# A change to a kernel

A Trainium2 kernel in raw Bass for eight cores. Each change is traced through the code before it is run; then its result is given, and at the end why.

## The inputs

From the reference program:

~~~python
D_MODEL = 1024
BATCH = 1
SEQ = 2048
DEPTH = 1
N_MEM = 256
GLA_HEADS = 4
GLA_DK = D_MODEL // 16
GLA_DV = D_MODEL // 8
GLA_RANK = 16
GLA_GATE_NORM = 16.0
GLA_CHUNK = 64
SB_HEADS = 4
SB_DH = D_MODEL // 16
SB_BLOCK = 128
SB_GROUPS = 8
MEM_HEADS = 4
MEM_DH = D_MODEL // 16
GLA_QK_W = GLA_HEADS * GLA_DK
GLA_V_W = GLA_HEADS * GLA_DV
SB_W = SB_HEADS * SB_DH
MEM_W = MEM_HEADS * MEM_DH
D_MIX = GLA_V_W + SB_W + MEM_W
SPLIT_NAMES = ("gla_q", "gla_k", "gla_v", "gla_gate", "gla_alpha",
               "sb_q", "sb_k", "sb_v", "sb_gate", "mem_q", "mem_gate")
SPLIT_SIZES = (GLA_QK_W, GLA_QK_W, GLA_V_W, GLA_V_W, GLA_RANK,
               SB_W, SB_W, SB_W, SB_W, MEM_W, MEM_W)
D_IN = 3088
ALPHA = (2.0 * DEPTH) ** 0.25
BETA = (8.0 * DEPTH) ** -0.25
LN_EPS = 1e-5
RMS_EPS = 1e-6
kernel_name = "gla_stickbreaking_memxattn_deepnorm_hybrid"
_drawn_inputs = setup_inputs
def setup_inputs(seed: int = 0) -> dict:
    key = jax.random.key(seed)
    ks = jax.random.split(key, 10)
    x = jax.random.normal(ks[0], (BATCH, SEQ, D_MODEL), jnp.float32)
    mem = jax.random.normal(ks[1], (BATCH, N_MEM, D_MODEL), jnp.float32)
    col_scale = np.full((D_IN,), D_MODEL ** -0.5, np.float32)
    off = 0
    for name, n in zip(SPLIT_NAMES, SPLIT_SIZES):
        if name in ("gla_v", "sb_v"):
            col_scale[off:off + n] *= BETA
        off += n
    w_in = jax.random.normal(ks[2], (DEPTH, D_MODEL, D_IN), jnp.float32) * jnp.asarray(col_scale)
    w_alpha2 = jax.random.normal(ks[3], (DEPTH, GLA_RANK, GLA_QK_W), jnp.float32) * GLA_RANK ** -0.5
    b_alpha = 0.1 * jax.random.normal(ks[4], (DEPTH, GLA_QK_W), jnp.float32)
    gla_norm_w = 1.0 + 0.02 * jax.random.normal(ks[5], (DEPTH, GLA_DV), jnp.float32)
    mkv_scale = np.concatenate([np.full((MEM_W,), D_MODEL ** -0.5, np.float32),
                                np.full((MEM_W,), D_MODEL ** -0.5 * BETA, np.float32)])
    w_mem_kv = jax.random.normal(ks[6], (DEPTH, D_MODEL, 2 * MEM_W), jnp.float32) * jnp.asarray(mkv_scale)
    w_out = jax.random.normal(ks[7], (DEPTH, D_MIX, D_MODEL), jnp.float32) * (D_MIX ** -0.5 * BETA)
    ln_g = 1.0 + 0.02 * jax.random.normal(ks[8], (DEPTH, D_MODEL), jnp.float32)
    ln_b = 0.02 * jax.random.normal(ks[9], (DEPTH, D_MODEL), jnp.float32)
    return {"x": x, "mem": mem, "w_in": w_in, "w_alpha2": w_alpha2, "b_alpha": b_alpha,
            "gla_norm_w": gla_norm_w, "w_mem_kv": w_mem_kv, "w_out": w_out,
            "ln_g": ln_g, "ln_b": ln_b}
def setup_inputs(seed=0):
    import zlib
    import numpy as np
    out = dict(_drawn_inputs(seed))
    spreads = {}
    factors = {'mem': 6.657,
     'b_alpha': 6.255,
     'gla_norm_w': 43.02,
     'w_mem_kv': 5.744,
     'ln_g': 8.984,
     'ln_b': 8.555}
    for name, (base, spread) in spreads.items():
        noise = np.random.default_rng([zlib.crc32(name.encode()), seed]).standard_normal(out[name].shape)
        drawn = base * np.exp(spread * noise) if base else spread * noise
        out[name] = __import__('jax').numpy.asarray(drawn.astype(out[name].dtype))
    for name, factor in factors.items():
        out[name] = (out[name] * factor).astype(out[name].dtype)
    return out
~~~

## The kernel

This version passes the check below. Parts that the changes do not touch are left out, as marked.

~~~python
import concourse.bass as bass
from concourse import mybir
from concourse.alu_op_type import AluOpType as ALU
from contextlib import ExitStack
F32 = mybir.dt.float32
F32R = mybir.dt.float32r
I32 = mybir.dt.int32
AX = mybir.AxisListType
ACT = mybir.ActivationFunctionType
CORES = 8
P = 128
T = 2048
D = 1024
KC = D // P
OWN = T // CORES
TILES = OWN // P
NPAIR = T // OWN
NPRE = NPAIR - 1
BANK = 512
N_MEM = 256
GLA_H, DK, DV, RANK = 4, 64, 128, 16
SB_H, DH = 4, 64
# ... lines 23 to 26 left out
HW = SB_H * DH
SCALE = DH ** -0.5
# ... lines 29 to 52 left out
def project_own(nc, ins, ident, later, ones, x_hi, x_lo, x_raw, wk, wvka, q_both, gate, gv, qs, att, kd, end_decay, mem_out, o_sb, state, scratch, units_ps, k_ps):
# ... lines 54 to 57 left out
    unit_at = {name: n for n, name in enumerate(UNITS)}
    item_at = {name: n for n, name in enumerate(ITEMS)}
# ... lines 60 to 63 left out
    dram |= {name: ins["w_own"][n] for n, name in enumerate(D_COLS)}
    dram |= {f"gq{n}": dram["gq"][:, n * D:(n + 1) * D] for n in range(2)}
    dram |= {"gv0": ins["w_gv"][0]} | {f"wvka{n}": ins["w_vka"][n] for n in range(2)}
    LOADS = ["x", "gk", "gq", *ITEMS[ITEMS.index("mq"):]]
    RS = 3
    NB = 2
    with ExitStack() as ctx:
        sb = lambda n, s, d=F32: ctx.enter_context(nc.sbuf_tensor(n, s, d))
        sem = lambda n: ctx.enter_context(nc.semaphore(n))
# ... lines 73 to 83 left out
        logit, soft = o_sb[:, 0:PAIRS, :], o_sb[:, PAIRS:2 * PAIRS, :]
# ... lines 85 to 93 left out
        bank = ctx.enter_context(nc.psum_tensor("own_bank", [P, 5, BANK], F32))
# ... lines 95 to 120 left out
        def act_count(name):
            return BY_ACT.index(name) + 1
        def taken(name):
            if name in TAKEN_BY_ACT:
                return evacuated_act, TAKEN_BY_ACT.index(name) + 1
            return evacuated, TAKEN_BY_DVE.index(name) + 1
        def flat(x):
            return x.rearrange("p k t -> p (k t)")
        def places(name):
# ... lines 130 to 134 left out
            n = "ab".index(at[1])
# ... lines 136 to 140 left out
        def parts(name):
# ... lines 142 to 144 left out
            if name[:-1] in PIECES:
                unit_, n = name[:-1], int(name[-1])
                size = 2 * D // PIECES[unit_]
                raw = quarter_raw(n)[:, D // 2:] if unit_ == "gk" else raw_of(LOADS.index(unit_))[:, n * size:(n + 1) * size]
                return [raw, *(words[:, n * size:(n + 1) * size] for words in places(unit_))]
            raw = raw_of(LOADS.index(name))
# ... lines 151 to 160 left out
        def x_quarter(q, *xs):
            ks = slice(q * KC // XQ, (q + 1) * KC // XQ)
# ... lines 163 to 170 left out
        def head_rows(h):
            return slice(h % 2 * DK, h % 2 * DK + DK)
        @block.sync
        def _(sp):
# ... lines 175 to 180 left out
            for n, name in list(enumerate(LOADS))[RS:]:
# ... lines 182 to 190 left out
        def _(pool):
            nc.gpsimd.memset(places("ga")[0][:, 0:KC * P].bitcast(F32), 0.0).then_inc(pads_set, 1)
            pool.wait_ge(pads_set, 1)
            for pad in mq_pad:
                for half in range(2):
                    rows = slice((1 - half) * DH, (2 - half) * DH)
                    nc.gpsimd.memset(pad[rows, half::2, :].bitcast(F32), 0.0).then_inc(pads_set, 1)
# ... lines 198 to 208 left out
            for l, c in enumerate(LEVELS):
                for n, (base, sign) in enumerate(((0, 1), (c - 1, -1))):
# ... lines 211 to 220 left out
        def _(act):
            load_table(nc, EXP_LN_SET)
            def round_item(name):
# ... lines 224 to 230 left out
                else:
                    n = LOADS.index("gq" if name == "gq1" else name)
# ... lines 233 to 237 left out
                raw, hi, _ = parts(name)
                nc.scalar.activation(hi, raw, ACT.Copy).then_inc(rounded, 1)
            def take(name):
                act.wait_ge(acc_ready, unit_at[name] + 1)
                acc = of_unit(name)
                if name in TAKEN_BY_ACT:
                    if name == "vm":
                        last = nc.scalar.activation(vm, acc, ACT.Copy)
                    elif name == "gv0":
                        last = nc.scalar.activation(gv[:, :, 0:2 * P], acc, ACT.Copy)
                    else:
                        for a in range(2):
                            last = nc.scalar.activation(qk[:, :, W + a * P:W + (a + 1) * P],
                                                        acc[:, a, :].rearrange("p (s t) -> p s t", t=P), ACT.Copy)
                    last.then_inc(evacuated_act, 1)
                    return
                if name == "km":
                    last = nc.scalar.activation(km[0], acc, ACT.Copy)
                else:
                    to = q_both if name == "sq" else mq_pad[0]
                    for half in range(2):
                        rows = slice(half * DH, (half + 1) * DH)
                        last = nc.scalar.activation(to[rows, half::2, :], acc[rows], ACT.Copy)
# ... lines 261 to 269 left out
            def take_g(s):
                act.wait_ge(summed, PAIRS * (s + 1))
                nc.scalar.activation(fac[:, s, FROM_START, :].rearrange("p (a t) -> p a t", t=P),
                                     gsum[:, :, s * P:(s + 1) * P], ACT.Copy, scale=1.0 / GATE_NORM).then_inc(g_copied, 1)
# ... lines 274 to 285 left out
            def copy_probs(s):
# ... lines 287 to 289 left out
                nc.scalar.activation(probsT[:, :, :].rearrange("p (b j) t -> p b j t", b=2),
                                     wide_ps.rearrange("p b (j t) -> p b j t", t=P), ACT.Copy
                                     ).then_inc(pt_done, 1)
            def spread_queries(s):
# ... lines 294 to 298 left out
                for l, c in enumerate(LEVELS):
                    for half in range(2):
                        rows = slice(half * DK, (half + 1) * DK)
                        last = nc.scalar.activation(
                            spread[rows, l, :, half, :].rearrange("p a (b r) -> p a b r", r=c),
                            fac[rows, s, l, :].rearrange("p (a b u r) -> p a b u r", a=PAIRS, u=2, r=c)[:, :, :, 1, :], ACT.Copy)
                    if l % 2 or l == NL - 1:
                        last.then_inc(spread_done, 1)
            for q in range(XQ):
                act.wait_ge(x_loaded[q], 16)
                (hi,), raw = x_quarter(q, x_hi)
                nc.scalar.activation(hi, raw, ACT.Copy).then_inc(x_rounded, 1)
# ... lines 311 to 338 left out
            nc.scalar.activation(kd[:, :], kd_ps, ACT.Copy).then_inc(natural, 1)
# ... lines 340 to 346 left out
        def _(dve):
# ... lines 348 to 351 left out
            def take(name):
# ... lines 353 to 357 left out
                if name in ("sq", "mq"):
                    hi, lo = (q_both, q_both) if name == "sq" else mq_pad
                    for half in range(2):
                        rows = slice(half * DH, (half + 1) * DH)
                        to = slice((1 - half) * DH, (2 - half) * DH) if name == "sq" else rows
                        last = nc.vector.tensor_tensor(lo[to, half::2, :], acc[rows], hi[rows, half::2, :].bitcast(F32),
# ... lines 364 to 379 left out
            def take_memory(s):
# ... lines 381 to 384 left out
                nc.vector.tensor_tensor(mem_out[:, s, :].rearrange("p (h d) -> p h d", d=DH),
                                        mo_ps[:, s, :].rearrange("p (h d) -> p h d", d=DH),
                                        inverse[:, s, :].rearrange("p (h a) -> p h a", a=1).to_broadcast([P, MEM_H, DH]),
# ... lines 388 to 391 left out
            def multiply(s):
                dve.wait_ge(fac_done, s + 1)
                dve.wait_ge(*taken("gq"))
                for l, c in enumerate(LEVELS):
# ... lines 396 to 434 left out
            for a in range(PAIRS):
                last = nc.vector.tensor_scalar(logit[:, a, :], logit_ps[:, a * OWN:(a + 1) * OWN], b2[:, a:a + 1], None, ALU.add)
# ... lines 437 to 443 left out
            for s in range(TILES):
                for a in range(PAIRS):
                    cols = slice(s * P, (s + 1) * P)
                    nc.vector.tensor_tensor_scan(gsum[:, a, cols], unit[:, :], soft[:, a, cols], 0.0, ALU.mult, ALU.add
# ... lines 448 to 473 left out
        def _(pe):
            def run(name, between=(), later_on=()):
# ... lines 476 to 491 left out
                elif name == "gk":
                    for q in range(XQ):
                        pe.wait_ge(x_split, q + 1)
                        pe.wait_ge(*split_done(f"gk{q}"))
                        for a, n in ((a, n) for a in range(2) for n in range(KC // XQ)):
                            k, at_ = q * KC // XQ + n, (q * 2 + a) * KC // XQ + n
                            ws = (w[:, at_ * P:(at_ + 1) * P] for w in (whi, wlo))
                            for i, (w, x) in enumerate(three_passes(*ws, x_hi[:, at, k], x_lo[:, at, k])):
                                last = nc.tensor.matmul(acc[:, a * OWN:(a + 1) * OWN], w, x, start=(k == 0 and a == 0 and i == 0),
                                                        stop=(k == KC - 1 and a == 1 and i == 2), skip_group_check=True)
                elif name in ("vm", "gv0", "sv"):
                    for i in range(2):
# ... lines 504 to 506 left out
                        for k in range(KC):
# ... lines 508 to 511 left out
                            for n, (w, x) in enumerate(three_passes(*ws, x_hi[:, at, k], x_lo[:, at, k])):
                                last = nc.tensor.matmul(acc[:, i * 2 * P:(i + 1) * 2 * P], x[:, i * P:(i + 1) * P], w,
                                                        start=(k == 0 and n == 0), stop=(k == KC - 1 and n == 2))
                else:
                    for a in range(2):
# ... lines 517 to 521 left out
                        for k in range(KC):
# ... lines 523 to 526 left out
                            for n, (w, x) in enumerate(three_passes(*ws, x_hi[:, at, k], x_lo[:, at, k])):
# ... lines 528 to 537 left out
            def scores(s):
# ... lines 539 to 541 left out
                for h in range(MEM_H):
                    out_ = wide_ps[:, h // 2, h % 2 * N_MEM:(h % 2 + 1) * N_MEM]
                    q = [m[:, h, s * P:(s + 1) * P] for m in mq_pad]
                    for n, (a, b) in enumerate(three_passes(*q, km[0][:, h // 2, :], km[1][:, h // 2, :])):
# ... lines 546 to 554 left out
            def memory_output(s):
# ... lines 556 to 558 left out
                for j in range(MEM_H * MB):
                    h, b = j // MB, j % MB
                    last = nc.tensor.matmul(mo_ps[:, s, h * DH:(h + 1) * DH], probsT[:, j, :], vm[:, b, h * DH:(h + 1) * DH],
                                            start=(b == 0), stop=(b == MB - 1))
                last.then_inc(mo_ready, 1)
            def level_bank(s, b):
                pe.wait_ge(spread_done, 4 * s + b + 1)
                if 4 * s + b >= 2:
                    before, of = divmod(4 * s + b - 2, 4)
                    pe.wait_ge(overlaid, before * (NL + 1) + min(2 * of + 2, NL))
                for l in range(2 * b, min(2 * b + 2, NL)):
                    for a in range(PAIRS):
                        at = (l % 2) * W + a * P
                        last = nc.tensor.matmul(lev_ps(b)[:, at:at + P], fac[:, s, l, a * P:(a + 1) * P],
                                                spread[:, l, a, :, :].rearrange("p h r -> p (h r)"), start=True, stop=True)
                last.then_inc(lev_ready, 1)
            def keys_queries(s):
                if s:
                    pe.wait_ge(overlaid, s * (NL + 1))
                for odd in range(2):
                    if odd:
                        pe.wait_ge(even_done, s + 1)
                    for h in range(odd, GLA_H, 2):
                        rows, a = head_rows(h), h // 2
                        last = nc.tensor.matmul(kq_ps[:, h * P:(h + 1) * P], qk[rows, s, a * P:(a + 1) * P],
                                                qk[rows, s, W + a * P:W + (a + 1) * P], start=True, stop=True)
                    last.then_inc(kq_ready if odd else even_done, 1)
            def turn_keys():
                pe.wait_ge(made, 5)
                pe.wait_ge(m_done, 1)
                for a in range(PAIRS):
                    last = nc.tensor.transpose(kd_ps[:, a * P:(a + 1) * P], fac[:, 0, TO_END, a * P:(a + 1) * P], ident[:])
                last.then_inc(turned, 1)
            run("gk")
            run("ga")
            run("gq", [logits])
            run("mq")
            run("sq")
            run("gv0")
            run("km")
            run("vm")
            run("sv", [lambda: scores(0)])
            level_bank(0, 0)
            level_bank(0, 1)
            turn_probs(0)
            keys_queries(0)
            turn_keys()
            scores(1)
            level_bank(0, 2)
            level_bank(0, 3)
            level_bank(1, 0)
            level_bank(1, 1)
            memory_output(0)
            run("sk", [lambda: level_bank(1, 2), lambda: level_bank(1, 3)], [lambda: turn_probs(1), lambda: keys_queries(1)])
            memory_output(1)
def stick_prefix(nc, ins, x_hi, x_lo, x_raw, wk, wvka, q_both, v_ps, kt_ps, ident, k_all, ga_all, o_sb, gate, w2_raw, w2, low_0, k_ps):
    NUNIT = NPAIR * SB_H
    SIG, PROD = 2, 3
    RS = 2
# ... lines 618 to 623 stand in the diff
        ps = lambda n, s: ctx.enter_context(nc.psum_tensor(n, s, F32))
        sem = lambda n: ctx.enter_context(nc.semaphore(n))
        k_both, k_lo = (sb(n, [P, 2, SB_H, OWN], F32R) for n in ("k_both", "k_lo"))
        v_both = sb("v_both", [P, 2, 2, SB_H, 2, DH], F32R)
        beta = sb("beta", [P, SIG, TILES, OWN])
        keep = sb("keep", [P, SIG, TILES, OWN])
        prod = sb("prod", [P, PROD, TILES, OWN + 1])
        carry = sb("carry", [P, SB_H, TILES])
        wT = [sb(f"wT_{part}", [P, 2, 2, TILES, P], F32R) for part in ("hi", "lo")]
        zs, tb, ob = ps("zs", [P, 2, BANK]), ps("tb", [P, BANK]), ps("ob", [P, SB_H, OWN])
        loaded = [sem(f"pre_loaded{s}") for s in range(RS)]
        gw_rounded, gw_split, gate_ready, gate_sig, gate_taken = (sem(n) for n in (
            "gw_rounded", "gw_split", "gate_ready", "gate_sig", "gate_taken"))
        x_rounded, x_split = sem("pre_x_rounded"), sem("pre_x_split")
        kt_ready, kt_rounded, kt_taken = sem("kt_ready"), sem("kt_rounded"), sem("kt_taken")
        k_copied, k_padded = sem("k_copied"), sem("k_padded")
        v_ready, v_rounded, v_taken = sem("v_ready"), sem("v_rounded"), sem("v_taken")
        k_ready, k_taken = sem("k_ready"), sem("k_taken")
        z_ready, sig_done, masked = sem("z_ready"), sem("sig_done"), sem("masked")
        scanned, carried, w_done, w_turned = sem("scanned"), sem("carried"), sem("w_done"), sem("w_turned")
        wt_rounded, wt_done, av_done, o_moved = sem("wt_rounded"), sem("wt_done"), sem("av_done"), sem("o_moved")
        w2_loaded, w2_rounded, w2_split = sem("w2_loaded"), sem("w2_rounded"), sem("w2_split")
        low_set, low_turned, low_rounded, low_done = (sem(n) for n in (
            "low_0_set", "low_0_turned", "low_0_rounded", "low_0_done"))
        block = ctx.enter_context(nc.Block())
        HEAD_ROWS = [(slice(half * DH, (half + 1) * DH), slice(half, None, 2)) for half in range(2)]
        QUARTERS = SB_H
        def near_x():
            raw = x_raw[:, (NPRE + NG + 1) % RS, 0:2 * D].rearrange("p (i d) -> p i d", d=D)
            return raw, x_hi[:, 0].rearrange("p k t -> p (k t)").rearrange("p (i d) -> p i d", d=D)
        def load_done(n):
            return loaded[n % RS], (n // RS + (n % RS > 0)) * 16
        def quarter(j, h):
            ks = slice(h * KC // QUARTERS, (h + 1) * KC // QUARTERS)
            raw = x_raw[:, (j - 1) % RS, 0:2 * D].rearrange("p (k t) -> p k t", t=OWN)
            return raw[:, ks], x_hi[:, j % 2, ks], x_lo[:, j % 2, ks]
        def gate_weights(g):
            raw = x_raw[:, (NPRE + g) % RS, 0:2 * D]
            if g == 0:
                return raw, *(x[:, (LAST - 1) % 2].rearrange("p k t -> p (k t)") for x in (x_hi, x_lo))
            if g in (1, V1):
                return raw, *(w[:, :, :, :].rearrange("p a k c -> p (a k c)") for w in wk)
            flat = (w[:, :, :].rearrange("p k c -> p (k c)") for w in wvka)
            return raw, *(w[:, (g - 2) * 2 * D:(g - 1) * 2 * D] for w in flat)
        def gate_bank(g):
            return (kt_ps, v_ps)[g % 2][:, :].rearrange("p (a s t) -> p a s t", a=2, s=TILES)
        def gate_view(g):
            return gate[:, :, 2 * g:2 * g + 2, :].rearrange("p s a t -> p a s t")
        @block.sync
        def _(sp):
            for n in range(1, NPRE + NG + 2):
                if RS < n < NPRE + RS:
                    sp.wait_ge(x_split, QUARTERS * (n - RS))
                elif n >= NPRE + RS:
                    sp.wait_ge(gw_split, n - NPRE - RS + 1)
                if n < NPRE:
                    src = ins["xT"][n].rearrange("p k t -> p (k t)")
                elif n < NPRE + NG:
                    src = ins["w_gate"][n - NPRE]
# ... lines 683 to 689 left out
            sp.wait_ge(*load_done(NPRE + NG + 1))
        @block.gpsimd
        def _(pool):
            for (_, heads), (others, _) in zip(HEAD_ROWS, HEAD_ROWS[::-1]):
                nc.gpsimd.memset(k_lo[others, :, heads, :].bitcast(F32), 0.0).then_inc(k_padded, 1)
            pool.wait_ge(k_padded, 2)
            nc.gpsimd.memset(low_0[:, :].bitcast(F32), 1.0).then_inc(low_set, 1)
            for n in range(SB_H):
                pool.wait_ge(sig_done, n + 1)
                for t in range(TILES):
                    for buf, fill in ((beta, 0.0), (keep, 1.0)):
                        part = buf[:, n % SIG, t, :]
                        last = nc.gpsimd.affine_select(out=part, in_=part, compare_op=ALU.is_gt, fill=fill, base=t * P,
                                                       pattern=[[-1, OWN]], channel_multiplier=1)
                last.then_inc(masked, 1)
            pool.wait_ge(low_set, 1)
        @block.scalar
        def _(act):
            def round_x(j, h):
                act.wait_ge(*load_done(j - 1))
                if j > 2:
                    act.wait_ge(k_ready, 2 * (j - 2))
                raw, hi, _ = quarter(j, h)
                nc.scalar.activation(hi, raw, ACT.Copy).then_inc(x_rounded, 1)
            def sigmoids(n):
                act.wait_ge(z_ready, n + 1)
                if n >= SIG:
                    act.wait_ge(w_done, n - SIG + 1)
                s = n % SIG
                z = zs[:, n % 2, :].rearrange("p (t k) -> p t k", t=TILES)
                nc.scalar.activation(beta[:, s], z, ACT.Sigmoid, scale=SCALE)
                nc.scalar.activation(keep[:, s], z, ACT.Sigmoid, scale=-SCALE).then_inc(sig_done, 1)
            def round_keys(j):
                if j:
                    act.wait_ge(kt_ready, j)
                if j >= 2:
                    act.wait_ge(z_ready, SB_H * (j - 1))
                for rows, heads in HEAD_ROWS:
                    last = nc.scalar.activation(k_both[rows, j % 2, heads, :], kt_ps[rows, :].rearrange("p (a t) -> p a t", a=2), ACT.Copy)
                last.then_inc(kt_rounded, 1)
            def round_values(j):
                if j:
                    act.wait_ge(v_ready, j)
                if j >= 2:
                    act.wait_ge(av_done, SB_H * (j - 1))
                nc.scalar.activation(v_both[:, j % 2, :, :, 0, :], v_ps[:, :].rearrange("p (i h d) -> p i h d", i=2, d=DH),
                                     ACT.Copy).then_inc(v_rounded, 1)
            def take_gla(j, i):
                act.wait_ge(k_ready, 2 * (j - 1) + i + 1)
                nc.scalar.activation(k_all[:, j - 1, i, :], k_ps[:, 0:HW], ACT.Copy)
                nc.scalar.activation(ga_all[:, j - 1, i, :], k_ps[:, HW:HW + RANK], ACT.Copy).then_inc(k_taken, 1)
            def round_wT(n):
                act.wait_ge(w_turned, n + 1)
                if n >= 2:
                    act.wait_ge(av_done, n - 1)
                nc.scalar.activation(wT[0][:, n % 2], tb[:, :].rearrange("p (i t q) -> p i t q", i=2, t=TILES), ACT.Copy
                                     ).then_inc(wt_rounded, 1)
            def round_gate_weights(g):
                n = NPRE + g
                act.wait_ge(*load_done(n))
                act.wait_ge(*((k_ready, 2 * (NPRE - 1)), (kt_ready, NPRE), (k_ready, 2 * NPRE), (k_ready, 2 * NPRE),
                              (gate_ready, 2))[g])
# ... lines 752 to 759 stand in the diff
                    last = nc.scalar.activation(gate_view(g)[:, a], gate_bank(g)[:, a], ACT.Sigmoid)
                last.then_inc(gate_sig, 1)
            round_keys(0)
            sigmoids(0)
            round_values(0)
            sigmoids(1)
            for n in range(NUNIT):
                j, h = divmod(n, SB_H)
                if n + 2 < NUNIT:
                    sigmoids(n + 2)
                if h == 0 and j >= 1:
                    take_gla(j, 1)
                if h == 1 and j + 1 < NPAIR:
                    round_keys(j + 1)
                if h == 2 and j + 1 < NPAIR:
                    take_gla(j + 1, 0)
                if j == LAST and 0 < h < NG:
                    gate_sigmoid(h - 1)
                if n == NUNIT - 1:
                    act.wait_ge(*load_done(NPRE + NG + 1))
                    act.wait_ge(gate_ready, 1)
# ... lines 781 to 786 stand in the diff
                    act.wait_ge(w2_loaded, 16)
                    nc.scalar.activation(w2[:, :], w2_raw[:, :], ACT.Copy).then_inc(w2_rounded, 1)
                if (j, h) == (LAST, 1):
                    act.wait_ge(low_set, 1)
                    act.wait_ge(low_turned, 1)
                    for rows in (slice(0, RANK), slice(HALF, HALF + RANK)):
                        last = nc.scalar.activation(low_0[rows, :], k_ps[0:RANK, :], ACT.Copy)
                    last.then_inc(low_rounded, 1)
                if j + 2 < NPAIR:
                    round_x(j + 2, h)
                if h == 3 and j + 1 < NPAIR:
                    round_values(j + 1)
# ... lines 799 to 805 stand in the diff
            def split_x(j, h):
                dve.wait_ge(x_rounded, QUARTERS * (j - 2) + h + 1)
                raw, hi, lo = quarter(j, h)
                nc.vector.tensor_tensor(lo, raw, hi.bitcast(F32), ALU.subtract).then_inc(x_split, 1)
            def split_keys(j):
                dve.wait_ge(kt_rounded, j + 1)
                for rows, heads in HEAD_ROWS:
                    last = nc.vector.tensor_tensor(k_lo[rows, j % 2, heads, :], kt_ps[rows, :].rearrange("p (a t) -> p a t", a=2),
                                                   k_both[rows, j % 2, heads, :].bitcast(F32), ALU.subtract)
                last.then_inc(kt_taken, 1)
                for (rows, heads), (others, _) in zip(HEAD_ROWS, HEAD_ROWS[::-1]):
                    last = nc.vector.tensor_copy(k_both[others, j % 2, heads, :], k_both[rows, j % 2, heads, :].bitcast(F32))
                last.then_inc(k_copied, 1)
            def split_values(j):
                dve.wait_ge(v_rounded, j + 1)
                nc.vector.tensor_tensor(v_both[:, j % 2, :, :, 1, :], v_ps[:, :].rearrange("p (i h d) -> p i h d", i=2, d=DH),
                                        v_both[:, j % 2, :, :, 0, :].bitcast(F32), ALU.subtract).then_inc(v_taken, 1)
            def weights(n):
                j, s, ring = n // SB_H, n % PROD, n % SIG
                if j == 0:
                    dve.wait_ge(masked, n + 1)
                else:
                    dve.wait_ge(sig_done, n + 1)
                if n >= PROD:
                    dve.wait_ge(w_turned, n - PROD + 1)
                before = carry[:, n % SB_H, :].rearrange("p (t a) -> p t a", a=1)
                if j == 0:
                    nc.vector.memset(prod[:, s, :, OWN:OWN + 1], 1.0)
                else:
                    dve.wait_ge(carried, n - SB_H + 1)
                    nc.vector.tensor_copy(prod[:, s, :, OWN:OWN + 1], before)
                for t in range(TILES):
                    k = keep[:, ring, t, :][:, ::-1]
                    last = nc.vector.tensor_tensor_scan(prod[:, s, t, 0:OWN][:, ::-1], k, k,
                                                        1.0 if j == 0 else before[:, t, :], ALU.mult, ALU.bypass)
                last.then_inc(scanned, 1)
                dve.wait_ge(scanned, n + 1)
                nc.vector.tensor_copy(before, prod[:, s, :, 0:1]).then_inc(carried, 1)
                nc.vector.tensor_tensor(prod[:, s, :, 1:OWN + 1], beta[:, ring], prod[:, s, :, 1:OWN + 1],
                                        ALU.mult).then_inc(w_done, 1)
            def split_wT(n):
                dve.wait_ge(wt_rounded, n + 1)
                nc.vector.tensor_tensor(wT[1][:, n % 2], tb[:, :].rearrange("p (i t q) -> p i t q", i=2, t=TILES),
# ... lines 849 to 857 stand in the diff
                    view = gate_view(g)[:, a]
                    last = nc.vector.tensor_tensor(view, view, gate_bank(g)[:, a], ALU.mult)
                last.then_inc(gate_taken, 1)
            def split_gate_weights(g):
                dve.wait_ge(gw_rounded, g + 1)
                raw, hi, lo = gate_weights(g)
                nc.vector.tensor_tensor(lo, raw, hi.bitcast(F32), ALU.subtract).then_inc(gw_split, 1)
            split_keys(0)
            split_values(0)
            weights(0)
            for n in range(NUNIT):
                j, h = divmod(n, SB_H)
                if n + 1 < NUNIT:
# ... lines 871 to 882 stand in the diff
                    nc.vector.tensor_tensor(w2[HALF:STACK, :], w2_raw[HALF:STACK, :], w2[HALF:STACK, :].bitcast(F32), ALU.subtract
                                            ).then_inc(w2_split, 1)
                if (j, h) == (LAST, 1):
# ... lines 886 to 895 stand in the diff
            def products(j):
                xs, todo = (x_hi[:, j % 2], x_lo[:, j % 2]), []
                def group(out, operands, wait, signal):
                    for n, (a, b) in enumerate(operands):
                        todo.append((out, a, b, n == 0, n == len(operands) - 1, wait if n == 0 else None,
                                     signal if n == len(operands) - 1 else None))
                def keys(a):
                    ops = [(w[:, k, :], x[:, k, :]) for k in range(KC) for w, x in three_passes(wk[0][:, a], wk[1][:, a], *xs)]
                    group(kt_ps[:, a * OWN:(a + 1) * OWN], ops, (kt_taken, j) if a == 0 else None, kt_ready if a else None)
                def by_token(out, i, cols, wait, signal):
                    ops = [(x[:, k, i * P:(i + 1) * P], w[:, k, cols]) for k in range(KC) for w, x in three_passes(*wvka, *xs)]
                    group(out, ops, wait, signal)
                def gla(i):
                    by_token(k_ps[:, 0:HW + RANK], i, slice(HW, VKA), (k_taken, 2 * (j - 1) + i), k_ready)
                if j == 1:
                    gla(0)
                for a in range(2):
                    keys(a)
                if j > 1:
                    gla(0)
                for i in range(2):
                    by_token(v_ps[:, i * HW:(i + 1) * HW], i, slice(0, HW), (v_taken, j) if i == 0 else None,
                             v_ready if i else None)
                gla(1)
                return todo
            def gate_products(g):
                out, todo = (kt_ps, v_ps)[g % 2], []
                whi, wlo = (w.rearrange("p (a k c) -> p a k c", a=2, c=P) for w in gate_weights(g)[1:])
                free = (gate_taken, g - 1) if g >= 2 else ((kt_taken, v_taken)[g], NPAIR)
                for a in range(2):
                    ops = [op for k in range(KC) for op in three_passes(whi[:, a, k], wlo[:, a, k], x_hi[:, X_OWN, k], x_lo[:, X_OWN, k])]
                    for n, (w, x) in enumerate(ops):
                        first, last = n == 0, n == len(ops) - 1
                        todo.append((out[:, a * OWN:(a + 1) * OWN], w, x, first, last, free if first and a == 0 else None,
                                     gate_ready if last and a else None))
                return todo
            def run(todo, first, end):
                for n in range(first, min(end, len(todo))):
                    out, a, b, start, stop, wait, signal = todo[n]
                    if wait and wait[1]:
                        pe.wait_ge(*wait)
                    last = nc.tensor.matmul(out, a, b, start=start, stop=stop)
                    if signal:
                        last.then_inc(signal, 1)
            def scores(n):
                j, h = divmod(n, SB_H)
                if h == 0:
                    pe.wait_ge(kt_taken, j + 1)
                    pe.wait_ge(k_copied, j + 1)
                if n == 0:
                    pe.wait_ge(k_padded, 2)
                if n >= 2:
                    pe.wait_ge(sig_done, n - 1)
                for t in range(TILES):
                    out, queries = zs[:, n % 2, t * OWN:(t + 1) * OWN], slice(t * P, (t + 1) * P)
                    nc.tensor.matmul(out, q_both[:, h, queries], k_both[:, j % 2, h, :], start=True, stop=False)
                    last = nc.tensor.matmul(out, q_both[:, h, queries], k_lo[:, j % 2, h, :], start=False, stop=True)
                last.then_inc(z_ready, 1)
            def turn(n):
# ... lines 955 to 962 left out
            def weighted_sum(n):
                j, h = divmod(n, SB_H)
# ... lines 965 to 967 left out
                for i in range(2):
                    for part in range(2):
                        last = nc.tensor.matmul(ob[:, h, :], v_both[:, j % 2, i, h, :, :].rearrange("p b d -> p (b d)"),
                                                wT[part][:, n % 2, i].rearrange("p t q -> p (t q)"),
                                                start=(n < SB_H and h % 2 == 0 and i == 0 and part == 0),
                                                stop=(j == NPAIR - 1 and h % 2 == 1 and i == 1 and part == 1),
                                                skip_group_check=True)
                last.then_inc(av_done, 1)
# ... lines 976 to 989 left out
            for n in range(NUNIT):
                j, h = divmod(n, SB_H)
                if j < LAST:
                    todo = products(j + 1)[0 if j else AT_START:]
                    share = len(todo) // SB_H
# ... lines 995 to 997 left out
                half = len(todo) // 2
                if n + 2 < NUNIT:
                    scores(n + 2)
                if 1 <= j < LAST and h == 0:
                    pe.wait_ge(x_split, QUARTERS * j)
                if j == LAST:
                    pe.wait_ge(gw_split, h + 1)
                if (j, h) == (LAST, 1):
                    turn_low()
                if n == NUNIT - 1:
                    half = len(todo)
                run(todo, 0, half)
                turn(n)
                run(todo, half, len(todo))
# ... lines 1012 to 1014 left out
            weighted_sum(NUNIT - 1)
def gla_prefix(nc, ins, x_hi, x_lo, x_words, wk, k_all, ga_all, ident, later, ones, w2, low_0, k_ps, state, gate, gv, mem_out, o_sb, w_raw, loads):
    with ExitStack() as ctx:
        sb = lambda n, s, d=F32: ctx.enter_context(nc.sbuf_tensor(n, s, d))
        ps = lambda n, s: ctx.enter_context(nc.psum_tensor(n, s, F32))
        sem = lambda n: ctx.enter_context(nc.semaphore(n))
# ... lines 1021 to 1058 left out
        def low_columns(b):
            cols = slice((b - 1) * BANK, min(b * BANK, NPRE * OWN - BANK))
            return cols, mt[0:RANK].rearrange("p k c -> p (k c)")[:, cols]
        @block.sync
        def _(sp):
# ... lines 1064 to 1077 left out
        def _(pool):
# ... lines 1079 to 1083 left out
            for b in range(1, KC // 2):
# ... lines 1085 to 1087 left out
                cols, _ = low_columns(b)
# ... lines 1089 to 1091 left out
        def _(act):
# ... lines 1093 to 1104 left out
            def round_la(p):
# ... lines 1106 to 1108 left out
                nc.scalar.activation(la_parts[0][:, p % 2], la[:, p % 2], ACT.Copy).then_inc(la_rounded, 1)
# ... lines 1110 to 1114 left out
            def round_kd(p):
# ... lines 1116 to 1118 left out
                nc.scalar.activation(kd_hi[:, p % 2], dec[:, p % 2], ACT.Copy).then_inc(kd_rounded, 1)
            def round_x(p, i):
# ... lines 1121 to 1124 left out
                nc.scalar.activation(x_hi[:, p % 2, i], x_raw[p % 2][:, i], ACT.Copy).then_inc(x_rounded, 1)
# ... lines 1126 to 1128 left out
            for b in range(1, KC // 2):
                act.wait_ge(low_turned, b)
                cols, turned = low_columns(b)
                nc.scalar.activation(low_t[0:RANK, cols], turned, ACT.Copy).then_inc(low_rounded, 1)
# ... lines 1133 to 1145 left out
            for p in range(1, NPRE):
# ... lines 1147 to 1157 left out
                if p == NPRE - 3:
                    act.wait_ge(ahead_gated, 2)
                    act.wait_ge(v1_ready, 1)
                    nc.scalar.activation(g_hi[:, :, GLA_H:KC], gate[:, :, GLA_H:KC], ACT.Copy).then_inc(ahead_rounded, 1)
            act.wait_ge(later_loaded, 16 * len(loads))
            act.wait_ge(v1_ready, 1)
            for n, k in enumerate(W_EARLY):
                nc.scalar.activation(early_parts(wk)[0][:, n], w_raw[:, k], ACT.Copy).then_inc(w_rounded, 1)
            act.wait_ge(m_done, NPRE)
            for b in range(0, KC // 2, 2):
                nc.scalar.activation(mt_sb[:, 2 * b:2 * b + 2, :], mt[:, 2 * b:2 * b + 2, :], ACT.Copy).then_inc(mt_taken[0], 1)
        @block.vector
        def _(dve):
# ... lines 1171 to 1219 left out
            gate_ahead(GLA_H, o_sb[:, 0::2, :].rearrange("p c (s t) -> p s c t", t=P))
# ... lines 1221 to 1238 left out
            for n, k in enumerate(W_EARLY):
# ... lines 1240 to 1246 left out
            for half in range(2):
                rows = slice(half * DK, (half + 1) * DK)
                nc.vector.tensor_copy(state[rows, 0, :, :], s_ps[rows, :, half * DV:(half + 1) * DV]).then_inc(s_done, 1)
# ... lines 1250 to 1252 left out
        def _(pe):
# ... lines 1254 to 1270 left out
            def sums(p, i):
# ... lines 1272 to 1280 left out
                for n, (a, b) in enumerate(ops):
# ... lines 1282 to 1284 left out
            def outer(p, i, ks):
                pe.wait_ge(x_split, 2 * p + i + 1)
                pe.wait_ge(kd_split, p + 1)
                for k in ks:
# ... lines 1289 to 1292 left out
                    cols = slice(k * P, (k + 1) * P)
                    ops = three_passes(x_hi[:, p % 2, i, cols], x_lo[:, p % 2, i, cols], kd_hi[:, p % 2, i, :], kd_lo[:, p % 2, i, :])
                    for n, (x, kd) in enumerate(ops):
# ... lines 1296 to 1300 left out
            def own_values(i, ks=range(KC)):
                for k in ks:
                    cols = slice(k * 2 * P, (k + 1) * 2 * P)
                    for n, (w, x) in enumerate(three_passes(wv1[0][:, cols], wv1[1][:, cols], own_hi[:, k], own_lo[:, k])):
# ... lines 1305 to 1342 left out
            for a in range(PAIRS):
                rows = slice(a * P, (a + 1) * P)
                for k in range(KC):
                    if a == 0 and k % 2 == 0:
                        pe.wait_ge(mt_taken[k // 2 % 2], k // 4 + 1)
                    last = nc.tensor.matmul(s_ps[:, a, :], mt_sb[:, k, rows], wv_raw[a][:, k * 2 * DV:(k + 1) * 2 * DV],
# ... lines 1349 to 1354 left out
def subtract_references(engine, fac, n):
    g = fac[:, n, FROM_START, :]
    for l, c in enumerate(LEVELS):
# ... lines 1358 to 1363 left out
def finish_own(nc, ident, gate, gv, qs, att, kd, end_decay, o_sb, state, x_hi, x_lo, wk, w_raw, x_own, nw, ln_w, ln_c, out):
# ... lines 1365 to 1368 left out
    with ExitStack() as ctx:
        sb = lambda n, s, d=F32: ctx.enter_context(nc.sbuf_tensor(n, s, d))
        sem = lambda n: ctx.enter_context(nc.semaphore(n))
        hi_place = sb("wo_hi", [P, KC - EARLY, D], F32R)
        lo_places = [x[:, 0:2].rearrange("p s k t -> p (s k t)").rearrange("p (n d) -> p n d", d=D) for x in (x_hi, x_lo)]
        def w_parts(k):
            n = W_ORDER.index(k)
# ... lines 1376 to 1382 left out
        mixed = o_sb[:, :, :].rearrange("p h t -> p (h t)").rearrange("p (s c) -> p s c", s=TILES)
# ... lines 1384 to 1390 left out
        bank = ctx.enter_context(nc.psum_tensor("mix_bank", [P, 8, BANK], F32))
# ... lines 1392 to 1404 left out
        HALVES = slice(0, D // 2), slice(D // 2, D)
# ... lines 1406 to 1408 left out
        def head_rows(h):
            return slice(h % 2 * DK, h % 2 * DK + DK)
        @block.gpsimd
        def _(pool):
            pool.wait_ge(scaled, 1)
            nc.gpsimd.tensor_tensor(y[:, 0, :], y[:, 0, :], ln_c[:, :], ALU.add).then_inc(shifted, 1)
        @block.scalar
        def _(act):
            def round_w(first, end):
                for k in W_ORDER[first:end]:
                    nc.scalar.activation(w_parts(k)[0], w_raw[:, k, :], ACT.Copy).then_inc(w_rounded, 1)
# ... lines 1420 to 1429 left out
            def round_gated(s):
                act.wait_ge(gated_done, s + 1)
                nc.scalar.activation(g_hi[:, s, 0:GLA_H], gated[:, s, 0:GLA_H], ACT.Copy).then_inc(hi_done, 1)
# ... lines 1433 to 1448 left out
            nc.scalar.activation(y[:, 0, :], y[:, 0, :], ACT.Copy, scale=rstd[:, 0:1]).then_inc(scaled, 1)
# ... lines 1450 to 1452 left out
            for half in range(2):
                act.wait_ge(final, half + 1)
                act.dma_start(out[1, :, HALVES[half]], y[:, 1, HALVES[half]]).then_inc(out_stored, 16)
            act.wait_ge(out_stored, 48)
        @block.vector
        def _(dve):
            nc.vector.memset(eps[:, 0:1], RMS_EPS).then_inc(consts_set, 1)
            nc.vector.memset(eps[:, 1:2], LN_EPS).then_inc(consts_set, 1)
            def update_state():
                dve.wait_ge(st_ready, 1)
                for a in range(PAIRS):
                    last = nc.vector.scalar_tensor_tensor(state[:, 1, a, :], state[:, 0, a, :], end_decay[:, a:a + 1],
                                                          st_ps[:, a * DV:(a + 1) * DV], ALU.mult, ALU.add)
# ... lines 1466 to 1471 left out
            def refine(n, step, counter, root, value, scale, addend):
# ... lines 1473 to 1475 left out
                nc.vector.tensor_scalar(v, value, scale, addend, ALU.mult, ALU.add).then_inc(counter, 1)
# ... lines 1477 to 1480 left out
                nc.vector.scalar_tensor_tensor(root, a, 1.5, root, ALU.add, ALU.mult).then_inc(counter, 1)
# ... lines 1482 to 1497 left out
            def residual(s, c):
                dve.wait_ge(y_ready, 2 * s + c + 1)
                cols = HALVES[c]
                nc.vector.scalar_tensor_tensor(y[:, s, cols], x_own[:, s, cols], ALPHA, y_ps(s, c), ALU.mult, ALU.add
# ... lines 1502 to 1528 left out
            for half in range(2):
                nc.vector.scalar_tensor_tensor(y[:, 1, HALVES[half]], y[:, 1, HALVES[half]], rstd[:, 1:2], ln_c[:, HALVES[half]],
                                               ALU.mult, ALU.add).then_inc(final, 1)
        @block.tensor
        def _(pe):
# ... lines 1534 to 1539 left out
            def attend(s):
                if s:
                    pe.wait_ge(st_done, 1)
                for h in (0, 2, 1, 3):
                    rows, a = head_rows(h), h // 2
                    if h == 1:
                        pe.wait_ge(o_even, s + 1)
                    nc.tensor.matmul(o_bank[s][:, h * DV:(h + 1) * DV], qs[rows, s, a * P:(a + 1) * P],
                                     state[rows, s, a, :], start=True, stop=False)
# ... lines 1549 to 1558 left out
            def project(s, c, k):
                n = W_ORDER.index(k)
# ... lines 1561 to 1563 left out
                for i, (g, w) in enumerate(ops):
# ... lines 1565 to 1568 left out
            for n, k in enumerate(AHEAD):
# ... lines 1570 to 1587 left out
def hybrid_layer(nc, ins, out):
    with ExitStack() as ctx:
        tensor = lambda c, n, s, d=F32: c.enter_context(nc.sbuf_tensor(n, s, d))
        two = lambda c, n, s: [tensor(c, f"{n}_{part}", s, F32R) for part in ("hi", "lo")]
# ... lines 1592 to 1602 left out
        o_sb = sb("o_sb", [P, SB_H, OWN])
# ... lines 1604 to 1610 left out
        with ExitStack() as first:
            wvka = two(first, "wvka", [P, KC, VKA])
            q_both = first.enter_context(nc.sbuf_tensor("q_both", [P, SB_H, OWN], F32R))
            v_ps, kt_ps = (first.enter_context(nc.psum_tensor(n, [P, BANK], F32)) for n in ("v_ps", "kt_ps"))
            project_own(nc, ins, ident, later, ones, x_hi, x_lo, x_raw, wk, wvka, q_both, gate, gv, qs, att, kd, end_decay, mem_out, o_sb, state, k_all, (v_ps, kt_ps), k_ps)
            stick_prefix(nc, ins, x_hi, x_lo, x_raw, wk, wvka, q_both, v_ps, kt_ps, ident, k_all, ga_all, o_sb, gate, w2_raw, w2_parts, low_0, k_ps)
# ... lines 1617 to 1623 left out
        gla_prefix(nc, ins, x_hi, x_lo, x_raw, wk, k_all, ga_all, ident, later, ones, w2_parts, low_0, k_ps, state, gate, gv, mem_out, o_sb, w_raw, loads)
        middle.close()
        finish_own(nc, ident, gate, gv, qs, att, kd, end_decay, o_sb, state, x_hi, x_lo, wk, w_raw, x_own, nw, ln_w, ln_c, out)
# ... lines 1627 to 1631 left out
def lay_out(inputs):
# ... lines 1633 to 1635 left out
    rows = lambda w: w.reshape(KC, P, -1).transpose(1, 0, 2)
# ... lines 1637 to 1646 left out
    shared = {
# ... lines 1648 to 1650 left out
        "w_mem": np.stack([chunks(w_kv[:, 0:HW]), rows(w_kv[:, HW:2 * HW]).reshape(P, 2 * D)]),
        "w_gv": np.stack([rows(cols(GV + n * 2 * P, 2 * P)).reshape(P, 2 * D) for n in range(2)]),
        "w_ga": np.concatenate([rows(cols(GA, RANK)).reshape(P, KC * RANK), a["b_alpha"][0].reshape(PAIRS, P).T], axis=1),
        "w_k": chunks(cols(SK, HW)),
        "w_vka": rows(vka).reshape(P, 2, KC // 2 * VKA).transpose(1, 0, 2),
        "memT": rows(mem.T),
        "w_alpha2": np.concatenate([a["w_alpha2"][0]] * 2), "gla_norm_w": a["gla_norm_w"],
        "w_out": rows(a["w_out"][0]), "ln_g": a["ln_g"], "ln_b": a["ln_b"],
# ... lines 1659 to 1661 left out
    for c in range(CORES):
        pairs = [x[(c - j) * OWN:(c - j + 1) * OWN] if j <= c else np.zeros((OWN, D), x.dtype) for j in range(NPAIR)]
        by_tile = [pair.reshape(2, P, D).transpose(1, 0, 2) for pair in pairs]
        xT = np.stack([rows(pair.T) for pair in pairs])
# ... lines 1666 to 1675 left out
~~~

## The check

Each version is built for the chip and then run in the instruction-level simulator with its race detector on. The run must end, and the outputs must be finite and agree with the reference within bounds. A version can fail by a data race, a semaphore race, a deadlock, NaN or inf, wrong values, a read of memory that it has not written, or a refusal by the build. The simulator fills memory that was never written with NaN and refuses most reads of bytes that still belong to an earlier tile.

## Change 1, to the kernel above

~~~diff
--- before.py
+++ after.py
@@ -618,6 +618,7 @@
     NG = len(GATE_COLS)
     LAST = NPAIR - 1
     V1 = NG
+    OUT_STEPS = slice(0, 2), slice(2, 3), slice(3, 4)
     GATE_STEPS = [(LAST - 1, 0), (LAST - 1, 2), (LAST, 0), (LAST, 1), (LAST, 2)]
     with ExitStack() as ctx:
         sb = lambda n, s, d=F32: ctx.enter_context(nc.sbuf_tensor(n, s, d))
@@ -752,8 +753,9 @@
                 raw, hi, _ = gate_weights(g)
                 nc.scalar.activation(hi, raw, ACT.Copy).then_inc(gw_rounded, 1)
             def move_output(c):
-                act.wait_ge(av_done, NUNIT - 2 + 2 * c)
-                nc.scalar.activation(o_sb[0:DH, 2 * c:2 * c + 2, :], ob[DH:2 * DH, 2 * c:2 * c + 2, :], ACT.Copy).then_inc(o_moved, 1)
+                heads = OUT_STEPS[c]
+                act.wait_ge(av_done, SB_H * LAST + heads.stop)
+                nc.scalar.activation(o_sb[0:DH, heads, :], ob[DH:2 * DH, heads, :], ACT.Copy).then_inc(o_moved, 1)
             def gate_sigmoid(g):
                 act.wait_ge(gate_ready, g + 1)
                 for a in range(2):
@@ -781,6 +783,7 @@
                     raw, hi = near_x()
                     for i in range(2):
                         last = nc.scalar.activation(hi[:, i], raw[:, i], ACT.Copy)
+                    move_output(0)
                     gate_sigmoid(NG - 1)
                 round_wT(n)
                 if n == SB_H:
@@ -799,7 +802,7 @@
                 if (j, h) in GATE_STEPS:
                     round_gate_weights(GATE_STEPS.index((j, h)))
             load_table(nc, EXP_LN_SET)
-            for c in range(2):
+            for c in (1, 2):
                 move_output(c)
         @block.vector
         def _(dve):
@@ -849,9 +852,8 @@
                                         wT[0][:, n % 2].bitcast(F32), ALU.subtract).then_inc(wt_done, 1)
             def sum_output(c):
                 dve.wait_ge(o_moved, c + 1)
-                for half, (rows, _) in enumerate(HEAD_ROWS):
-                    h = 2 * c + half
-                    nc.vector.tensor_tensor(o_sb[rows, 2 * c, :], ob[0:DH, h, :], o_sb[0:DH, h, :], ALU.add)
+                for h in range(SB_H)[OUT_STEPS[c]]:
+                    nc.vector.tensor_tensor(o_sb[HEAD_ROWS[h % 2][0], h // 2 * 2, :], ob[0:DH, h, :], o_sb[0:DH, h, :], ALU.add)
             def take_gate(g):
                 dve.wait_ge(gate_sig, g + 1)
                 for a in range(2):
@@ -871,12 +873,18 @@
                     weights(n + 1)
                 if h == 1 and j + 1 < NPAIR:
                     split_keys(j + 1)
+                if divmod(n - 1, SB_H) in GATE_STEPS:
+                    split_gate_weights(GATE_STEPS.index(divmod(n - 1, SB_H)))
+                if n == NUNIT - 1:
+                    sum_output(0)
+                    for g in (NG - 2, NG - 1):
+                        take_gate(g)
                 split_wT(n)
                 if j + 2 < NPAIR:
                     split_x(j + 2, h)
                 if h == 3 and j + 1 < NPAIR:
                     split_values(j + 1)
-                if j == LAST and 0 < h < NG:
+                if j == LAST and 0 < h < NG - 1:
                     take_gate(h - 1)
                 if n == SB_H:
                     dve.wait_ge(w2_rounded, 1)
@@ -886,10 +894,7 @@
                     dve.wait_ge(low_rounded, 1)
                     nc.vector.tensor_tensor(low_0[LO_ROW:LO_ROW + RANK, :], k_ps[0:RANK, :], low_0[0:RANK, :].bitcast(F32),
                                             ALU.subtract).then_inc(low_done, 1)
-                if (j, h) in GATE_STEPS:
-                    split_gate_weights(GATE_STEPS.index((j, h)))
-            take_gate(NG - 1)
-            for c in range(2):
+            for c in (1, 2):
                 sum_output(c)
         @block.tensor
         def _(pe):
~~~

### Trace

**Step 1, the diff by hunk.**
- Names: `OUT_STEPS` gives head slices 0:2, 2:3, 3:4.
- `move_output(c)`: ACT copy from `ob` rows 64:128 to `o_sb` rows 0:64. The wait becomes `SB_H * LAST + heads.stop`.
- ACT loop, n == 31: `move_output(0)` placed before `gate_sigmoid(NG - 1)`.
- ACT tail: moves 1 and 2, after `load_table`.
- `sum_output(c)`: DVE sums per head.
- DVE loop: `split_gate_weights` moves from the end of unit n to unit n+1, ahead of `split_wT`. At n == 31, `sum_output(0)` and `take_gate(2)`, `take_gate(3)` come before `split_wT(31)`. The old `take_gate` line narrows to h < NG - 1.
- DVE tail: the old `take_gate(NG - 1)` is gone, and sums 1 and 2 remain.

**Step 2, constants.** NPAIR = 8, NPRE = 7, LAST = 7, NUNIT = 32. `GATE_STEPS` has five entries, and the wait tuple in `round_gate_weights` has five for g = 0..NG, so NG = 4. The steps are n = 24, 26, 28, 29, 30.

**Step 3, do the delayed gate splits starve PE?** At n = 0, `divmod(-1, 4)` is (-1, 3), which is not a step. The splits now run at DVE n = 25, 27, 29, 30, 31. PE waits `gw_split` for 1, 2, 3, 4 at n = 28, 29, 30, 31.
- Third split, DVE n = 29: it follows `weights(30)`, which needs `sig_done` 31 and `w_turned` 28, both from PE work up to unit 28. `gw_rounded` 3 comes from ACT at the end of n = 28.
- Fourth split, DVE n = 30: `weights(31)` needs `sig_done` 32, from `scores(31)` at PE n = 29, and `w_turned` 29. `gw_rounded` 4 comes at the end of ACT n = 29.

Each supply lies before the wait it feeds.

**Step 4, the loads.** The sync queue waits `gw_split, n - 8` for n >= 9. n = 11 needs 3 (slot 1, last used by g = 2) and n = 12 needs 4 (slot 0, last used by g = 3). The fourth split is at DVE n = 30, so the near-x load reaches ACT n = 31 without anything from DVE n = 31. The fifth split needs `gw_rounded` 5, incremented at the end of ACT n = 30 once load 11 is in. The ring stays guarded by the same counter.

**Step 5, does n = 31 form a cycle?** ACT: `gate_sigmoid(2)` needs `gate_ready` 3. Then come near x, `move_output(0)` with `av_done` 28 + 2 = 30, `gate_sigmoid(3)` with `gate_ready` 4, and `round_wT(31)`, which itself asks for `av_done` 30. The first new wait is therefore no stronger than one already at that unit. The line that issues `weighted_sum(n)` is left out. Its tail call after the loop is `weighted_sum(NUNIT - 1)`, so units up to 30 are issued inside the loop.

DVE n = 31: `split_gate_weights(4)`, `sum_output(0)` on `o_moved` 1, `take_gate(2)` and `take_gate(3)` on `gate_sig` 3 and 4, then `split_wT(31)` on `wt_rounded` 32. PE's `gate_products(3)` waits `gate_taken` 2, supplied by `take_gate(0)` at n = 29 and `take_gate(1)` at n = 30, since 0 < h < 3 keeps both. PE runs that whole list before `turn(31)` because `half = len(todo)`. Gate product, sigmoid, take, rounding and split follow one another with no edge backwards. Gates 0..3 are each taken once, in order.

**Step 6, indices of the sums.** `range(SB_H)[OUT_STEPS[c]]` gives (0, 1), (2), (3). Destinations: h = 0 rows 0:64 column block 0; h = 1 rows 64:128 block 0; h = 2 rows 0:64 block 2; h = 3 rows 64:128 block 2. Head 1 reads `o_sb[0:DH, 1]`, which head 0 does not overwrite; head 3 reads block 3. These match the old `2 * c` places. Each operation has one PSUM and one SBUF tensor, which is legal for VectorE. `o_moved` reaches 1, 2, 3, matching `c + 1`.

**Step 7, banks of `ob`.** `ob` is [P, 4, 256] fp32, 4096 bytes per partition, two 2 KiB banks: heads 0 and 1 in the first, 2 and 3 in the second. The `start` flag on `h % 2 == 0` confirms that pairing.
- `move_output(0)`: `av_done` 30 means units 28 and 29, the last of heads 0 and 1, are complete. Units 30 and 31 write the second bank only. The read is clear of them.
- `sum_output(0)` reads the first bank, on `o_moved` 1. Also clear.

**Step 8, `move_output(1)`.** `heads.stop` is 3, so the wait is `av_done` >= 31, after unit 30. The read is `ob[64:128, 2:3, :]`, second bank, quadrants 2 and 3. Is unit 31 finished, or held back, at that time? `weighted_sum(31)` writes `ob[:, 3, :]` with a stationary operand of 2 × 64 = 128 columns, so all 128 partitions of the same bank. Its four matmuls need unit 31's split weights: DVE `split_wT(31)`, behind ACT `round_wT(31)`. ACT then goes on through the table load to `move_output(1)`, with only `av_done` 31 in the way. PE has no printed wait on `o_moved`, and the kernel's signals from ACT after `round_wT(31)` are not among the inputs of the last product. The wait lines 965 to 967 are unseen, but a wait there on `o_moved` 2 would need n == 31 treated specially, and that code is untouched by the diff while before it `o_moved` 2 itself required `av_done` 32: a cycle. So nothing orders the ACT read against PE's write.

**Step 9, are disjoint columns enough?** The two touch columns 0:256 and 256:512 of one bank. The Trainium skill, page "PSUM — Partial Sum Buffer", states that two engines on the same bank × quadrant collide even at disjoint columns, that the hardware does not arbitrate, and that readers get wrong data. The old wait for heads 2 and 3 was 30 + 2 = 32, past every write of that bank; the new value drops that ordering.

**Step 10, the DVE side.** `sum_output(1)` waits `o_moved` 2, which rests on `av_done` 31 only, and reads `ob[0:64, 2]`, quadrants 0 and 1 of the bank that unit 31 may still be writing. The same conflict with PE exists there. `move_output(2)` waits `av_done` 32, so it is clear of PE. It may overlap `sum_output(1)`, but they use quadrants 2, 3 against 0, 1, which may be accessed together.

**Step 11, weighing.** The schedule changes close without a cycle, and the arithmetic of heads and gates is right. The split of the second output step leaves head 2's evacuation unordered with `weighted_sum(31)` in the same PSUM bank and quadrants. The bytes differ, so values in the simulator might survive; the only uncertainty is whether the detector judges by bank, and the check counts bank conflicts among data races. The forecast is a data race on the second bank of `ob`.

Verdict before the run: it fails with a data race (chance of passing: 14 in 100).

### Result

The version failed with a data race.

~~~text
PsumBankConflict: PSUM bank conflict (core 0): PE WRITE(ob) and the earlier DVE READ(ob) both use PSUM bank 7, partitions 0-31, and nothing orders them: the earlier instruction is DVE instruction #369 and engine PE is only synchronized with DVE instructions through #368.
Prior Instruction I-2056 : DVE TensorTensor wait:S[o_moved]>=2 out=[dt.float32@o_sb_set+512:[[1024, 64], [1, 256]]] in=[dt.float32@ob_set+512:[[1024, 64], [1, 256]], dt.float32@o_sb_set+512:[[1024, 64], [1, 256]]] op=AluOpType.add 
Current Instruction I-3841 :  PE Matmult wait:S[wt_done]>=32 out=[dt.float32@ob_set+768:[[1024, 128], [1, 256]]] in=[dt.float32r@wT_hi_set+512:[[1024, 128], [1, 256]], dt.float32r@v_both_set+1408:[[2048, 128], [1, 128]]] start_tensor_calc=False stop_tensor_calc=False tile_size=(128, 128) tile_position=(0, 0) 
~~~

## Trying a fix

Steps 8 and 10 found it: DVE #369 is `sum_output(1)` on `o_moved` 2, reading head 2; the PE matmul is `weighted_sum(31)`, writing head 3 in bank 7. `av_done` 31 covers head 2 only. The wait must count both heads of a bank: 30, 32, 32.

~~~diff
--- before.py
+++ after.py
@@ -755,5 +755,5 @@
             def move_output(c):
                 heads = OUT_STEPS[c]
-                act.wait_ge(av_done, SB_H * LAST + heads.stop)
+                act.wait_ge(av_done, SB_H * LAST + (heads.stop + 1) // 2 * 2)
                 nc.scalar.activation(o_sb[0:DH, heads, :], ob[DH:2 * DH, heads, :], ACT.Copy).then_inc(o_moved, 1)
             def gate_sigmoid(g):
~~~

Moves 1 and 2 now follow all 32 sums, and `sum_output(1)` inherits that through `o_moved` 2. Move 0 still waits for 30, so unit 31 gains no wait before its product and no cycle arises. ACT on head 3 may overlap DVE on head 2, but in other quadrants and on disjoint `o_sb` bytes. The remaining risk is a later fault that the stop hid, such as one in the shifted gate work; it weighs little. Chance of passing: 90 in 100.

The patched version passed the check.

The pass confirms that waits of 30, 32 and 32 end the conflict, and that the shifted gate splits and takes close without a race or deadlock; the patched version was not run on a chip. It is a cure: every write of the second bank of `ob` now precedes its readers. Given up is head 2's evacuation ahead of unit 31's product. The split 2:3 and 3:4 stays, but both moves share one threshold.

## Why change 1 failed

The deciding rule, on the Trainium skill's page "PSUM — Partial Sum Buffer", is per bank and quadrant: disjoint columns still collide. Before the change, the wait of 32 for heads 2 and 3 protected the ACT copy, and `o_moved` passed that order on to the DVE sums. By that page a chip would be harmed too if the accesses overlap: `PSUM_COLLISION` and wrong data for the reader (not run).

The trace in hindsight. The forecast was right. Steps 8 to 10 decided it and hold: the threshold against the last product, the bank rule, and the DVE read. Step 8 reasoned around the left-out lines 965 to 967; the message shows that they give PE no order after the DVE read. The ACT conflict of step 8 is not named in the message. Step 11's doubt, whether the detector judges by bank, is settled: it does. The patched version keeps the moved gate splits and takes, so its pass supports steps 3 to 5. It also keeps `sum_output(1)` and `move_output(2)` unordered in different quadrants of one bank, which agrees with the end of step 10.

To carry over. When the evacuation of a PSUM tensor is split into smaller steps, compare each step's wait with the last matmul that writes anywhere in the same bank and quadrants, not just with the last one that writes the columns read. A matmul there that the step is not ordered after must itself be ordered after the step's read.
